# A change to a kernel

A Trainium2 kernel in raw Bass. Each change is traced through the code before it is run; then its result is given, and at the end why.

## The inputs

From the reference program:

~~~python
D_MODEL = 1024
BATCH = 1
SEQ = 512
DEPTH = 1
CHUNK = 64
D_MIX = D_MODEL
HEAD_DIM = 64
N_HEADS_A = 8
N_HEADS_B = 8
D_A = N_HEADS_A * HEAD_DIM
D_B = N_HEADS_B * HEAD_DIM
SG_BLOCK = 128
Q_BLOCK = 128
D_FF = 2816
CONV_W = 3
EPS = 1e-6
D_IN = 2 * D_A + 3 * D_B + N_HEADS_B
D_MIX_2 = D_MODEL
DN_WIDTH = D_MIX_2 // 2
DN_HEAD_K = 128
DN_HEAD_V = 128
DN_HEADS = DN_WIDTH // DN_HEAD_V
CONV_WIDTH = 4
DF_WIDTH = D_MIX_2 - DN_WIDTH
DF_HEAD_QK = 64
DF_HEAD_V = 2 * DF_HEAD_QK
DF_HEADS = DF_WIDTH // DF_HEAD_V
DN_QK = DN_HEADS * DN_HEAD_K
DN_V = DN_HEADS * DN_HEAD_V
DF_QK = DF_HEADS * 2 * DF_HEAD_QK
DF_V = DF_HEADS * DF_HEAD_V
COL_SIZES = (DN_QK, DN_QK, DN_V, DN_V, DN_HEADS, DN_HEADS, DF_QK, DF_QK, DF_V, DF_V)
IN_COLS = sum(COL_SIZES)
COL_OFFSETS = tuple(int(o) for o in np.cumsum(COL_SIZES)[:-1])
_drawn_inputs = setup_inputs
def setup_inputs(seed=0):
    out = dict(first_inputs(seed))
    for name, value in second_inputs(seed + 1).items():
        if name != "x":
            out[name + "_2"] = value
    return out
def setup_inputs(seed=0):
    import zlib
    import numpy as np
    out = dict(_drawn_inputs(seed))
    spreads = {}
    factors = {'norm_mix_g': 2.924,
     'sg_ln_g': 7.09,
     'norm_ffn_g': 4.031,
     'b_conv': 3.631,
     'dn_out_gain_2': 2.917,
     'q_gain_2': 7.882,
     'k_gain_2': 7.853,
     'lambda_q1_2': 6.177,
     'lambda_k1_2': 8.0,
     'df_out_gain_2': 3.71}
    for name, (base, spread) in spreads.items():
        noise = np.random.default_rng([zlib.crc32(name.encode()), seed]).standard_normal(out[name].shape)
        drawn = base * np.exp(spread * noise) if base else spread * noise
        out[name] = __import__('jax').numpy.asarray(drawn.astype(out[name].dtype))
    for name, factor in factors.items():
        out[name] = (out[name] * factor).astype(out[name].dtype)
    return out
~~~

## The kernel

This version passes the check below. Parts that the changes do not touch are left out, as marked.

~~~python
from contextlib import ExitStack
import numpy as np
import concourse.bass as bass
from concourse import mybir
F32 = mybir.dt.float32
F32R = mybir.dt.float32r
ALU = mybir.AluOpType
ACT = mybir.ActivationFunctionType
AX_X = mybir.AxisListType.X
P = 128
T = 512
D = 1024
KC = D // P
NB = T // P
HD = 64
CH = 64
FF = 2816
NFF = FF // P
EPS = 1e-6
NEG = -1e30
LEVELS = 6
LAMBDA_INIT = 0.2
U_VB = 0
U_VA = 4
U_F = 8
U_QK = 9
U_UA = 17
U_WO = 21
U_UP = 29
U_DN = U_UP + 2 * NFF
U_BA = U_DN + NFF
U_KQV = U_BA + 1
U_DFV = U_KQV + 12
U_DFQK = U_DFV + 4
U_Z = U_DFQK + 8
U_WO2 = U_Z + 8
UNITS = U_WO2 + 8
RING = 4
G_F = 0
G_QK = 1
G_UA = 9
G_WO = 13
G_UP = 21
G_DN = G_UP + 2 * NFF
G_BA = G_DN + KC
G_KQV = G_BA + 1
G_DFQK = G_KQV + 12
G_Z = G_DFQK + 8
G_WO2 = G_Z + 8
_at = 0
def _cols(n):
    global _at
    _at += n
    return _at - n
C_GMIX, C_GFFN, C_GFIN, C_GN2 = (_cols(KC) for _ in range(4))
C_SGG = _cols(4)
C_FCW = _cols(2 * NFF * 3)
C_FCB = _cols(2 * NFF)
C_DCW = _cols(12 * 4)
C_FB, C_ALOG, C_DTB, C_DNG, C_QG, C_KG, C_DFG = (_cols(1) for _ in range(7))
C_LAM = _cols(4)
NPAR = _at
K_ID, K_ONE, K_HALF, K_CAUSAL, K_GNEG, K_LV = 0, 128, 256, 384, 896, 1024
NCON = K_LV + 128 * LEVELS
# ... lines 65 to 75 left out
]
def _level(b, l):
    return [(what, (x, l)) for what in ("Y", "Z", "X") if l or what != "Z" for x in (b, b + 1)]
def _prepare(b):
    unit = [("dfqk", 2 * b + n) for n in range(4)]
    return ([("T", b), ("T", b + 1), unit[0]] + _level(b, 0) + _level(b, 1) + [unit[1]] + _level(b, 2)
            + [unit[2]] + _level(b, 3) + [unit[3]] + _level(b, 4) + _level(b, 5) + [("W", b), ("W", b + 1)])
def step(b, l):
    return (b // 2) * 2 * LEVELS + 2 * l + b % 2
def _projections():
    order = [("ba", 0)]
    for t in range(12):
        order.append(("kqv", t))
        if t == 0:
            order.append(("lam", 0))
        if 1 <= t <= 3:
            order.append(("rows", t - 1))
        if t == 5:
            order.append(("cols", 0))
        if t in (6, 10):
            order.append(("l2r", t // 4 - 1))
        if t >= 7:
            order.append(("l2b", t - 7))
        if 2 <= t <= 9:
            order.append(("l2s", t - 2))
    return order + [("l2b", 5), ("l2b", 6), ("l2b", 7), ("dfv", 0)]
MIX2_ORDER = (
    _projections() + _prepare(0) + _prepare(2)
    + [("A", 0), ("scan", 0), ("scan", 1), ("A", 1), ("scan", 2), ("B", 0), ("scan", 3), ("C", 0),
       ("A", 2), ("scan", 4), ("B", 1), ("scan", 5), ("C", 1), ("scan", 6),
       ("A", 3), ("scan", 7), ("B", 2), ("z", 0), ("C", 2), ("z", 1), ("B", 3), ("z", 2), ("C", 3),
       ("z", 3), ("z", 4), ("z", 5), ("z", 6), ("z", 7), ("silu", 0)]
    + [("out", t) for t in range(8)]
)
PCOL = [P * i * (i + 1) // 2 for i in range(NB)]
PALL = P * NB * (NB + 1) // 2
def build(nc, x_t, wstream, params, consts, sgw_t, sgb, out_t):
    with ExitStack() as ctx:
        here = [16512]
        def place(name, shape, dt, at=None):
            size = 4 * int(np.prod(shape[1:]))
            if at is None:
                at = here[0]
                here[0] += (size + 31) // 32 * 32
            return nc.alloc_sbuf_tensor_at(name, shape, dt, offset=at)
        def sem(name):
            return ctx.enter_context(nc.semaphore(name))
        X = place("X", [P, KC, T], F32)
        GH = place("GH", [P, KC, T], F32R)
        GL = place("GL", [P, KC, T], F32R)
        RAW = place("RAW", [P, RING, 1024], F32)
        HI = place("HI", [P, RING, 1024], F32R)
        LO = place("LO", [P, RING, 1024], F32R)
        CON = place("CON", [P, NCON], F32)
        PAR = place("PAR", [P, NPAR], F32)
        RB = place("RB", [P, T], F32)
        SM = place("SM", [P, 320], F32)
        arena = here[0]
        KB = 1024
        MT = place("MT", [P, 8, T], F32, arena)
        KT1 = place("KT1", [P, 4, T], F32, arena + 16 * KB)
        VB = place("VB", [P, NB, 512], F32, arena + 24 * KB)
        P1 = place("P1", [P, 2, PALL], F32, arena + 32 * KB)
        PT1 = place("PT1", [P, NB, T], F32, arena + 42 * KB)
        NCB = place("NCB", [P, 2, T], F32, arena + 50 * KB)
        NCD = place("NCD", [P, 2, T], F32, arena + 54 * KB)
        FR = place("FR", [P, 3, T], F32, arena + 58 * KB)
        SGW = place("SGW", [P, 8, P], F32, arena + 64 * KB)
        SGB = place("SGB", [P, 4, P], F32, arena + 68 * KB)
        VA = place("VA", [P, NB, 512], F32, arena + 70 * KB)
        SQV = place("SQV", [P, NB, 512], F32, arena + 78 * KB)
        MH = place("MH", [P, KC, T], F32R, arena + 64 * KB)
        ML = place("ML", [P, KC, T], F32R, arena + 80 * KB)
        AH = place("AH", [P, NFF, T], F32R, arena)
        AL = place("AL", [P, NFF, T], F32R, arena + 44 * KB)
        AB = place("AB", [P, 2, T + 2], F32, arena + 88 * KB)
        YC = place("YC", [P, 2, T], F32, arena + 88 * KB + 4128)
        SQ = place("SQ", [P, 2, T], F32, arena + 96 * KB + 96)
        ACC = SQ[:, 1, :]
        assert arena + 100 * KB + 96 <= 229368, arena
        SQB, ACCB = YC[:, 0, :], YC[:, 1, :]
        KT = place("KT", [P, 4, T], F32, arena)
        QT = place("QT", [P, 4, T], F32, arena + 8 * KB)
        VT = place("VT", [P, 4, T], F32, arena + 16 * KB)
        EG = place("EG", [P, 4, T], F32, arena + 24 * KB)
        AQK = place("AQK", [P, NB, 4, P], F32, arena + 32 * KB)
        KDEC = place("KDEC", [P, NB, 4, P], F32, arena + 40 * KB)
        TR = arena + 48 * KB
        NT = place("NT", [P, 2, 4, P], F32, TR)
        XI = place("XI", [P, 2, 4, P], F32, TR + 4 * KB)
        XT = place("XT", [P, 2, 4, P], F32, TR + 8 * KB)
        YM = place("YM", [P, 2, 4, P], F32, TR + 12 * KB)
        KBE = place("KBE", [P, 2, 4, P], F32, TR + 16 * KB)
        VBT = place("VBT", [P, 2, 4, P], F32, TR + 20 * KB)
        CB = place("CB", [P, 2, T + 4], F32, TR)
# ... lines 171 to 173 left out
        BR = place("BR", [P, T], F32, TR + 11 * KB)
        SQ2 = place("SQ2", [P, 2, T], F32, TR + 13 * KB)
        P0 = place("P0", [P, 2, PALL], F32, TR)
        PB = place("PB", [P, PALL], F32, TR + 10 * KB)
        PT2 = place("PT2", [P, NB, T], F32, TR + 15 * KB)
        DQ = place("DQ", [P, 4, T], F32, arena + 72 * KB)
        DK = place("DK", [P, 4, T], F32, arena + 80 * KB)
        DV = place("DV", [P, NB, 512], F32, arena + 88 * KB)
        RS = place("RS", [P, T], F32, arena + 96 * KB)
        SQD = place("SQD", [P, T], F32, arena + 96 * KB)
        QNW = place("QNW", [P, T], F32, arena + 98 * KB)
        ZT = place("ZT", [P, 8, T], F32, arena + 32 * KB)
        ST = place("ST", [P, 4, P], F32, arena + 96 * KB)
        SQO = place("SQO", [P, 8, T], F32, TR)
        PS = [ctx.enter_context(nc.psum_tensor(f"bank{b}", [P, 512], F32)) for b in range(8)]
        EPSC = SM[:, 0:4]
        RCOL = SM[:, 4:8]
        MX = SM[:, 8:24].rearrange("p (a b) -> p a b", a=2)
        SU = SM[:, 24:40].rearrange("p (a b) -> p a b", a=2)
        RC = SM[:, 40:56].rearrange("p (a b) -> p a b", a=2)
        LP, LE, NEGLAM = SM[:, 56:58], SM[:, 58:60], SM[:, 60:61]
        EA = SM[:, 61:62]
        S1 = SM[:, 62:64]
        LNS, LNV = SM[:, 64:96], SM[:, 96:128]
        COLS = SM[:, 128:192].rearrange("p (b q h) -> p b q h", b=NB, q=4)
        MXA = SM[:, 192:200]
        R1C, SS2C = SM[:, 272:276], SM[:, 276:280]
        GG = SM[:, 280:288]
        L2C = SM[:, 200:232].rearrange("p (t b) -> p t b", b=NB)
        OC = SM[:, 232:264].rearrange("p (t b) -> p t b", b=NB)
        QNC = SM[:, 264:272].rearrange("p (b h) -> p b h", h=2)
        IDENT, ONES, HALF = (CON[:, c:c + P] for c in (K_ID, K_ONE, K_HALF))
        CAUSAL = CON[:, K_CAUSAL:K_CAUSAL + 512]
        GNEG = CON[:, K_GNEG:K_GNEG + P]
        def level_mask(l):
            return CON[:, K_LV + P * l:K_LV + P * (l + 1)]
        def par(c, n=1, p0=0, p1=P):
            return PAR[p0:p1, c:c + n]
        def heads(ap):
            return ap.rearrange("p (h c) -> p h c", h=4)
# ... lines 214 to 221 left out
        r1_root, r1_made, r1_mm, ms_made = sem("r1_root"), sem("r1_made"), sem("r1_mm"), sem("ms_made")
        mh_made, ml_made = sem("mh_made"), sem("ml_made")
        rms_made, rcol_made, rb_mm, rb_ready = sem("rms_made"), sem("rcol_made"), sem("rb_mm"), sem("rb_ready")
        gh_made, gl_made, x_updated = sem("gh_made"), sem("gl_made"), sem("x_updated")
# ... lines 226 to 244 left out
        cv_a, cv_v, cv_s = sem("cv_a"), sem("cv_v"), sem("cv_s")
        cols_mm, cols_made, gcb_mm, gcb_made = (sem(n) for n in ("cols_mm", "cols_made", "gcb_mm", "gcb_made"))
        dfv_freed = sem("dfv_freed")
        l2_sq, l2_mm, l2_rt, l2_rc, l2_bc, l2_made = (
            sem(n) for n in ("l2_sq", "l2_mm", "l2_rt", "l2_rc", "l2_bc", "l2_made"))
# ... lines 250 to 263 left out
        def bank_of(g):
            return PS[g % 2]
# ... lines 266 to 268 left out
            def load(pair, slot):
                sp.dma_start(RAW[:, 2 * slot:2 * slot + 2, :],
                             wstream[pair].rearrange("p (a n) -> p a n", a=2)).then_inc(w_landed[slot], 16)
            def load_x(k):
                sp.dma_start(X[:, k, :], x_t[P * k:P * (k + 1), :]).then_inc(x_landed[k], 16)
# ... lines 274 to 291 left out
        def _(pool):
            def split(slot, done, unit):
                pool.wait_ge(w_landed[slot // 2], done)
                pool.tensor_tensor(HI[:, slot, :].rearrange("p (a n) -> p a n", n=P),
                                   RAW[:, slot, :].rearrange("p (a n) -> p a n", n=P),
                                   ONES.unsqueeze(1).to_broadcast([P, KC, P]), ALU.mult).then_inc(hi_made, 1)
                pool.wait_ge(hi_made, unit + 1)
                pool.tensor_tensor(LO[:, slot, :], RAW[:, slot, :], HI[:, slot, :].bitcast(F32),
                                   ALU.subtract).then_inc(unit_split, 1)
# ... lines 301 to 308 left out
        def _(pe):
            def three(out, w, x, k, first, last, flip=False):
                (wh, wl), (xh, xl) = w, x
                for n, (a, b) in enumerate(((wh, xh), (wh, xl), (wl, xh))):
                    if flip:
                        a, b = b, a
                    mm = pe.matmul(out, a, b, start=(first and n == 0), stop=(last and n == 2))
                return mm
            def ring(u, blk, n=P):
                s = u % RING
                return HI[:, s, n * blk:n * (blk + 1)], LO[:, s, n * blk:n * (blk + 1)]
            def product(u, g, made, m0, high=GH, low=GL, ks=range(KC)):
                pe.wait_ge(unit_split, u + 1)
                if g >= 2:
                    pe.wait_ge(gemm_freed, g - 1)
                for k in ks:
                    pe.wait_ge(made, m0 + k + 1)
                    mm = three(bank_of(g)[:, :], ring(u, k), (high[:, k, :], low[:, k, :]), k, k == 0, k == KC - 1)
                if k == KC - 1:
                    mm.then_inc(unit_done, 1)
            def product_tokens(u0, banks, split0):
                for u in range(u0, u0 + 4):
                    pe.wait_ge(unit_split, u + 1)
                    for kk in range(2):
                        k = 2 * (u - u0) + kk
                        pe.wait_ge(gl_made, split0 + k + 1)
                        for b in range(NB):
                            mm = three(PS[banks[b]][:, :], ring(u, kk, 512),
                                       (GH[:, k, P * b:P * (b + 1)], GL[:, k, P * b:P * (b + 1)]),
                                       k, k == 0, k == KC - 1, flip=True)
                    mm.then_inc(unit_done, 1)
            def token_sums(out, src, groups=ONES[:, 0:1]):
                n = groups.shape[1]
                for b in range(NB):
                    mm = pe.matmul(out[:, n * b:n * (b + 1)], src[:, P * b:P * (b + 1)], groups, start=True, stop=True)
                return mm
            def over_rows(out, column):
                for b in range(NB):
                    mm = pe.matmul(out[:, P * b:P * (b + 1)], column(b), IDENT, start=True, stop=True)
                return mm
            def sum_squares(n):
                pe.wait_ge(sq_added, KC * (n + 1))
                token_sums(PS[7], ACC).then_inc(ss_made, 1)
            def spread_rms(n):
                pe.wait_ge(rcol_made, n + 1)
                over_rows(PS[7], lambda b: RCOL[:, b:b + 1].to_broadcast([P, P])).then_inc(rb_mm, 1)
            pe.wait_ge(con_landed, 16)
            product_tokens(U_VB, (2, 3, 4, 5), 0)
            sum_squares(0)
            pe.wait_ge(rms_made, 1)
            spread_rms(0)
            pe.wait_ge(rb_ready, 1)
            product_tokens(U_VA, (6, 7, 0, 1), 0)
            pe.wait_ge(va_freed, 4)
# ... lines 363 to 378 left out
            def turn(h):
                for i in range(NB):
                    n = NB * h + i
                    pe.wait_ge(p_ready, n + 1)
                    if n >= 2:
                        pe.wait_ge(pt_freed, n - 1)
                    for j in range(i + 1):
                        mm = pe.transpose(PS[4 + n % 2][:, P * j:P * (j + 1)],
                                          P1[:, h % 2, PCOL[i] + P * j:PCOL[i] + P * (j + 1)], IDENT)
                    mm.then_inc(pt_mm, 1)
            def attend(h):
                pe.wait_ge(pt_freed, NB * (h + 1))
                if h % 2 == 0 and h >= 2:
                    pe.wait_ge(attended, h // 2)
                r = 64 * (h % 2)
                for j in range(NB):
                    mm = pe.matmul(PS[6][r:r + 64, P * j:T], VB[:, j, 64 * h:64 * (h + 1)], PT1[:, j, P * j:T],
                                   start=(j == 0), stop=(j == NB - 1))
                mm.then_inc(pv_made, 1)
            def gate(p):
                pe.wait_ge(vn_ready, 1)
                pe.wait_ge(sgw_masked, 1)
                pe.wait_ge(gemm_freed, G_WO)
                if p >= 2:
                    pe.wait_ge(gated, p - 1)
                for b in range(NB):
                    for e in range(2):
                        hh = 2 * p + e
                        mm = pe.matmul(PS[p % 2][64 * e:64 * e + 64, P * b:P * (b + 1)],
                                       VA[:, b, 64 * hh:64 * (hh + 1)], SGW[:, hh, :], start=True, stop=True)
                mm.then_inc(gate_mm, 1)
# ... lines 410 to 451 left out
                    if n % 8 == 7:
                        mm.then_inc(unit_done, 1)
                    elif c == NFF - 1:
                        mm.then_inc(down_done, 1)
            def lam():
                pe.wait_ge(lam_prod, 1)
                pe.matmul(PS[2][:, 0:2], ONES[0:64, :], LP[0:64, :], start=True, stop=True).then_inc(lam_mm, 1)
            def rows_to_columns():
                pe.wait_ge(rows_ready, 1)
                for b in range(NB):
                    mm = pe.transpose(PS[4][:, P * b:P * (b + 1)], RS[:, P * b:P * (b + 1)], IDENT)
                mm.then_inc(cols_mm, 1)
                for h in range(4):
                    if h >= 2:
                        pe.wait_ge(gcb_made, h - 1)
                    pe.matmul(PS[2 + h % 2][:, :], IDENT[0:4, h:h + 1].to_broadcast([4, P]), RS[0:4, :],
                              start=True, stop=True).then_inc(gcb_mm, 1)
            def head_sums(t):
                pe.wait_ge(l2_sq, t + 1)
                token_sums(PS[5][:, NB * t:NB * (t + 1)], SQ2[:, t % 2, :]).then_inc(l2_mm, 1)
            def spread_norm(t):
                pe.wait_ge(l2_rc, t // 4 + 1)
                if t >= 2:
                    pe.wait_ge(l2_made, t - 1)
                else:
                    pe.wait_ge(gcb_made, 4)
                over_rows(PS[2 + t % 2], lambda b: L2C[:, t, b:b + 1].to_broadcast([P, P])).then_inc(l2_bc, 1)
            def qk_sums(n):
                pe.wait_ge(qn_sq, n + 1)
                token_sums(bank_of(G_DFQK + n), SQD, HALF[:, 0:P:HD]).then_inc(qn_mm, 1)
            def spread_qk(n):
                pe.wait_ge(qn_wide, n + 1)
                over_rows(bank_of(G_DFQK + n), lambda b: QNW[:, P * b:P * (b + 1)]).then_inc(qn_bc, 1)
            def blk(b):
                return slice(P * b, P * (b + 1))
            def banks_for(b):
                return (PS[2 + 3 * (b % 2)], PS[3 + 3 * (b % 2)], PS[4 + 3 * (b % 2)])
            def token_major(b):
                A, B, C = banks_for(b)
                if b < 2:
                    pe.wait_ge(l2_made, 8)
                    pe.wait_ge(cv_s, 12)
                    pe.wait_ge(cols_made, 1)
                    pe.wait_ge(dfv_freed, 2)
                else:
                    pe.wait_ge(uw_made, 2 * (b - 1))
                for h in range(4):
                    mm = pe.transpose(A[:, blk(h)], KT[:, h, blk(b)], IDENT)
                mm.then_inc(tk_mm, 1)
                for h in range(4):
                    mm = pe.transpose(B[:, blk(h)], VT[:, h, blk(b)], IDENT)
                mm.then_inc(tv_mm, 1)
                for h in range(4):
# ... lines 505 to 510 left out
            def inverse_y(b, l):
                A = banks_for(b)[0]
                s = b % 2
                if l == 0:
                    pe.wait_ge(nt_made, b + 1)
                else:
                    pe.wait_ge(xi_made, step(b, l - 1) + 1)
                for h in range(4):
                    rhs = IDENT if l == 0 else XI[:, s, h, :]
                    mm = pe.matmul(A[:, blk(h)], NT[:, s, h, :], rhs, start=True, stop=True)
                mm.then_inc(y_mm, 1)
            def inverse_z(b, l):
                s = b % 2
                pe.wait_ge(ym_made, step(b, l) + 1)
                pe.wait_ge(xt_made, step(b, l - 1) + 1)
                for h in range(4):
                    mm = pe.matmul(banks_for(b)[1][:, blk(h)], XT[:, s, h, :], YM[:, s, h, :], start=True, stop=True)
                mm.then_inc(z_mm, 1)
            def inverse_x(b, l):
                pe.wait_ge(xi_made, step(b, l) + 1)
                if l >= 1:
                    pe.wait_ge(xt_made, step(b, l - 1) + 1)
                for h in range(4):
                    mm = pe.transpose(banks_for(b)[2][:, blk(h)], XI[:, b % 2, h, :], IDENT)
                mm.then_inc(xt_mm, 1)
            def solve(b):
                A, B, C = banks_for(b)
                s = b % 2
                pe.wait_ge(xt_made, step(b, LEVELS - 1) + 1)
                pe.wait_ge(vbt_made, b + 1)
                for h in range(4):
                    mm = pe.matmul(A[:, blk(h)], XT[:, s, h, :], VBT[:, s, h, :], start=True, stop=True)
                mm.then_inc(u_mm, 1)
                for h in range(4):
                    mm = pe.matmul(B[:, blk(h)], KBE[:, s, h, :], XT[:, s, h, :], start=True, stop=True)
                mm.then_inc(w_mm, 1)
# ... lines 547 to 567 left out
            def df_scores(h):
                pe.wait_ge(qn_made, 8)
                pe.wait_ge(uw_made, 8)
                for i in range(NB):
                    for c in range(2):
                        e = 2 * (NB * h + i) + c
                        if e >= 2:
                            pe.wait_ge(dexp, e - 1)
                        pe.matmul(PS[2 + c][:, 0:P * (i + 1)], DQ[64 * c:64 * c + 64, h, blk(i)],
                                  DK[64 * c:64 * c + 64, h, 0:P * (i + 1)], start=True, stop=True)\
                          .then_inc(ds_mm, 1)
            def df_turn(h):
                for i in range(NB):
                    n = NB * h + i
                    pe.wait_ge(dw_made, n + 1)
                    if n >= 1:
                        pe.wait_ge(dpt_freed, n)
                    for j in range(i + 1):
                        mm = pe.transpose(PS[4][:, blk(j)], P0[:, h % 2, PCOL[i] + P * j:PCOL[i] + P * (j + 1)], IDENT)
                    mm.then_inc(dpt_mm, 1)
            def df_attend(h):
                pe.wait_ge(dpt_freed, NB * (h + 1))
                if h >= 1:
                    pe.wait_ge(dpv_freed, h)
                for j in range(NB):
                    mm = pe.matmul(PS[5][:, P * j:T], DV[:, j, blk(h)], PT2[:, j, P * j:T],
                                   start=(j == 0), stop=(j == NB - 1))
                mm.then_inc(dpv_mm, 1)
            def out_sums(t):
                pe.wait_ge(o_sq, t + 1)
                token_sums(PS[4][:, NB * t:NB * (t + 1)], SQO[:, t, :]).then_inc(o_mm, 1)
            def spread_out(t):
                pe.wait_ge(o_rc, 1)
                if t >= 3:
                    pe.wait_ge(o_made, t - 2)
                over_rows(PS[(2, 3, 5)[t % 3]], lambda b: OC[:, t, b:b + 1].to_broadcast([P, P])).then_inc(o_bc, 1)
            for what, n in MIX2_ORDER:
                if what == "lam":
# ... lines 606 to 609 left out
                    pe.wait_ge(sqb_added, KC)
                    token_sums(PS[7][:, NB:2 * NB], ACCB).then_inc(ss_made, 1)
                elif what == "kqv":
                    product(U_KQV + n, G_KQV + n, gl_made, 2 * KC)
                    if n == 0:
                        spread_rms(2)
                        pe.wait_ge(r1_made, 1)
                        over_rows(PS[6], lambda b: R1C[:, b:b + 1].to_broadcast([P, P])).then_inc(r1_mm, 1)
                elif what == "cols":
                    rows_to_columns()
                elif what == "dfv":
                    pe.wait_ge(gemm_freed, G_DFQK)
                    pe.wait_ge(x_updated, KC)
                    product_tokens(U_DFV, (6, 7, 0, 1), 2 * KC)
                    pe.wait_ge(dfv_freed, 4)
                elif what == "l2s":
                    head_sums(n)
                elif what == "l2b":
                    spread_norm(n)
                elif what == "dfqk":
                    if n >= 1:
                        qk_sums(n - 1)
                    if n >= 2:
                        pe.wait_ge(qn_made, n - 1)
                    product(U_DFQK + n, G_DFQK + n, gl_made, 2 * KC)
# ... lines 635 to 669 left out
        def _(act):
# ... lines 671 to 674 left out
            def square_tile(n, k):
                if KC * n + k >= 1:
                    act.wait_ge(sq_added, KC * n + k)
                act.activation(SQ[:, 0, :], X[:, k, :], ACT.Square).then_inc(sq_made, 1)
            def root(n):
                act.wait_ge(ss_made, n + 1)
                act.activation(RCOL, PS[7][:, 0:NB], ACT.Sqrt, scale=1.0 / D, bias=EPSC[:, 0:1])\
                   .then_inc(rms_made, 1)
                act.wait_ge(rb_mm, n + 1)
                act.activation(RB[:, :], PS[7][:, :], ACT.Copy).then_inc(rb_ready, 1)
            def high(src, k, gain=None):
                act.activation(GH[:, k, :], src, ACT.Copy, scale=1.0 if gain is None else gain)\
                   .then_inc(gh_made, 1)
# ... lines 688 to 693 left out
            for e in range(2):
                act.dma_start(SGB[64 * e:64 * e + 64, :, :],
                              sgb[:, e, :].unsqueeze(0).to_broadcast([64, 4, P])).then_inc(sg_landed, 16)
            root(0)
            act.wait_ge(rcol_made, 1)
            act.wait_ge(unit_done, U_VB + 4)
            for b in range(NB):
                act.activation(VB[:, b, :], PS[2 + b][:, :], ACT.Copy, scale=RCOL[:, b:b + 1]).then_inc(vb_freed, 1)
            act.wait_ge(unit_done, U_VA + 4)
            for b, bank in enumerate((6, 7, 0, 1)):
                act.activation(VA[:, b, :], PS[bank][:, :], ACT.Gelu, scale=RCOL[:, b:b + 1]).then_inc(va_freed, 1)
            act.wait_ge(ln_centered, 1)
            act.activation(SQV[:, :, :], VA[:, :, :], ACT.Square).then_inc(ln_squared, 1)
            act.wait_ge(ln_summed, 1)
            act.activation(LNV, LNV, ACT.Sqrt, scale=1.0 / HD, bias=EPSC[:, 0:1]).then_inc(ln_root, 1)
# ... lines 709 to 714 left out
            for what, h in MIX1_ORDER:
                if what == "A":
                    act.wait_ge(ncb_mm, h + 1)
                    if h >= 2:
                        act.wait_ge(max_made, NB * (h - 1))
                    act.activation(NCB[:, h % 2, :], PS[7][:, :], ACT.Copy).then_inc(ncb_made, 1)
                    for i in range(NB):
                        s = NB * h + i
# ... lines 723 to 729 left out
                elif what == "B":
                    if h >= 1:
                        act.wait_ge(pv_made, h)
                    for i in range(NB):
                        n = NB * h + i
                        act.wait_ge(pt_mm, n + 1)
                        act.activation(PT1[:, 0:i + 1, P * i:P * (i + 1)],
                                       PS[4 + n % 2][:, 0:P * (i + 1)].rearrange("p (j c) -> p j c", c=P),
                                       ACT.Copy).then_inc(pt_freed, 1)
                elif what == "gelu":
                    for p in range(4):
                        act.wait_ge(gemm_freed, G_UA + p + 1)
                        act.activation(MT[:, p, :], MT[:, p, :], ACT.Gelu).then_inc(gelu_made, 1)
                elif what == "split":
                    if h < 4:
                        act.wait_ge(gated, 4)
                    else:
                        act.wait_ge(attended, h - 3)
                    act.activation(MH[:, h, :], MT[:, h, :], ACT.Copy).then_inc(mh_made, 1)
            for m in range(KC):
                act.wait_ge(gemm_freed, G_WO + m + 1)
# ... lines 751 to 753 left out
            def feed_forward(t):
                for gv in range(2):
                    act.wait_ge(gemm_freed, 2 * t + (G_UP + gv + 1))
                    act.activation(YC[:, gv, :], AB[:, gv, 2:T + 2], ACT.Identity,
                                   scale=PAR[:, bass.ds(6 * t + (C_FCW + 3 * gv + 2), 1)],
                                   bias=PAR[:, bass.ds(2 * t + (C_FCB + gv), 1)]).then_inc(conv_started, 1)
                act.wait_ge(conv_made, 2 * t + 1)
                act.activation(YC[:, 0, :], YC[:, 0, :], ACT.Silu).then_inc(silu_ff, 1)
                act.wait_ge(ff_made, t + 1)
                act.activation(AH[:, bass.ds(t, 1), :], YC[:, 0:1, :], ACT.Copy).then_inc(ah_made, 1)
            feed_forward(0)
            with act.Fori(1, NFF) as t:
# ... lines 766 to 769 left out
            for m in range(KC):
# ... lines 771 to 773 left out
                if m:
                    act.wait_ge(sqb_added, m)
                act.activation(SQB, X[:, m, :], ACT.Square, scale=par(C_GFIN + m)).then_inc(sqb_made, 1)
            act.wait_ge(ss_made, 4)
            act.activation(R1C, PS[7][:, 0:NB], ACT.Sqrt, scale=1.0 / D, bias=EPSC[:, 0:1]).then_inc(r1_root, 1)
            act.wait_ge(ms_made, 1)
            act.activation(RCOL, SS2C, ACT.Sqrt, scale=1.0 / D, bias=EPSC[:, 0:1]).then_inc(rms_made, 1)
            act.wait_ge(rb_mm, 3)
            act.activation(RB[:, :], PS[7][:, :], ACT.Copy).then_inc(rb_ready, 1)
            def rows(stage):
                if stage == 0:
                    act.activation(EA[0:4, :], par(C_ALOG, 1, 0, 4), ACT.Exp).then_inc(ba_a, 1)
                    act.wait_ge(ba_v, 1)
                    act.activation(R2[0:4, :], R1[0:4, :], ACT.Abs).then_inc(ba_a, 1)
# ... lines 788 to 792 left out
                elif stage == 1:
                    act.wait_ge(ba_v, 3)
                    act.activation(R3[32:36, :], RS[0:4, :], ACT.Exp).then_inc(ba_a, 1)
                    act.activation(RS[96:100, :], R1[0:4, :], ACT.Exp).then_inc(ba_a, 1)
            def tile_of(t):
                return (KT, QT, VT)[t // 4][:, t % 4, :]
            for what, n in MIX2_ORDER:
                if what == "lam":
                    act.wait_ge(lam_mm, 1)
                    act.activation(LE, PS[2][:, 0:2], ACT.Exp).then_inc(lam_exp, 1)
                elif what == "rows":
                    rows(n)
                elif what == "kqv":
                    act.wait_ge(gemm_freed, G_KQV + n + 1)
                    act.activation(tile_of(n), CB[:, n % 2, 3:T + 3], ACT.Copy,
                                   scale=par(C_DCW + 4 * n + 3)).then_inc(cv_a, 1)
                    act.wait_ge(cv_v, n + 1)
                    act.activation(tile_of(n), tile_of(n), ACT.Silu).then_inc(cv_s, 1)
                elif what == "cols":
                    for h in range(4):
                        act.wait_ge(gcb_mm, h + 1)
                        act.activation(EG[:, h, :], PS[2 + h % 2][:, :], ACT.Copy).then_inc(gcb_made, 1)
                elif what == "dfv":
                    act.wait_ge(rcol_made, 3)
                    act.wait_ge(unit_done, U_DFV + 4)
                    for b, bank in enumerate((6, 7, 0, 1)):
                        act.activation(DV[:, b, :], PS[bank][:, :], ACT.Copy, scale=RCOL[:, b:b + 1])\
                           .then_inc(dfv_freed, 1)
                elif what == "l2s":
                    act.wait_ge(cv_s, n + 1)
                    if n >= 2:
                        act.wait_ge(l2_mm, n - 1)
                    act.activation(SQ2[:, n % 2, :], tile_of(n), ACT.Square).then_inc(l2_sq, 1)
                elif what == "l2r":
                    act.wait_ge(l2_mm, 4 * n + 4)
                    act.activation(L2C[:, 4 * n:4 * n + 4, :],
                                   PS[5][:, 16 * n:16 * n + 16].rearrange("p (t b) -> p t b", b=NB), ACT.Sqrt,
                                   scale=1.0 if n == 0 else 128.0,
                                   bias=EPSC[:, 0:1] if n == 0 else EPSC[:, 1:2]).then_inc(l2_rt, 1)
                elif what == "dfqk" or (what == "A" and n == 0):
                    if what == "dfqk":
                        m = n - 1
                    else:
                        m = 7
                    if m >= 0:
                        tile = (DQ if m % 2 == 0 else DK)[:, m // 2, :]
                        act.wait_ge(gemm_freed, G_DFQK + m + 1)
                        if m >= 1:
                            act.wait_ge(qn_mm, m)
                        act.activation(SQD[:, :], tile, ACT.Square).then_inc(qn_sq, 1)
                        act.wait_ge(qn_mm, m + 1)
                        if m >= 1:
# ... lines 845 to 849 left out
                        act.activation(QNW[:, :].rearrange("p (b h c) -> p b h c", h=2, c=HD),
                                       QNC.unsqueeze(3).to_broadcast([P, NB, 2, HD]), ACT.Copy).then_inc(qn_wide, 1)
                elif what == "T":
                    act.wait_ge(d_made, n + 1)
                    act.activation(NT[:, n % 2, :, :], NT[:, n % 2, :, :], ACT.Exp).then_inc(d_exp, 1)
                    act.activation(EG[:, :, P * n:P * (n + 1)], EG[:, :, P * n:P * (n + 1)], ACT.Exp)\
                       .then_inc(eg_made, 1)
                elif what == "X":
                    b, l = n
                    act.wait_ge(xt_mm, step(b, l) + 1)
                    act.activation(XT[:, b % 2, :, :], heads(PS[4 + 3 * (b % 2)][:, :]), ACT.Copy)\
                       .then_inc(xt_made, 1)
                elif what == "W":
                    act.wait_ge(u_mm, n + 1)
                    act.activation(VT[:, :, P * n:P * (n + 1)], heads(PS[2 + 3 * (n % 2)][:, :]), ACT.Copy)\
                       .then_inc(uw_made, 1)
                    act.wait_ge(w_mm, n + 1)
# ... lines 867 to 873 left out
                elif what == "B":
                    if n >= 1:
                        act.wait_ge(dpv_mm, n)
                    for i in range(NB):
                        m = NB * n + i
                        act.wait_ge(dpt_mm, m + 1)
                        act.activation(PT2[:, 0:i + 1, P * i:P * (i + 1)],
                                       PS[4][:, 0:P * (i + 1)].rearrange("p (j c) -> p j c", c=P),
                                       ACT.Copy).then_inc(dpt_freed, 1)
                elif what == "C":
                    act.wait_ge(dpv_mm, n + 1)
                    act.activation(DQ[:, n, :], PS[5][:, :], ACT.Copy).then_inc(dpv_freed, 1)
                elif what == "silu":
                    for t in range(8):
# ... lines 888 to 891 left out
                    for t in range(8):
                        act.activation(SQO[:, t, :], (QT, DQ)[t // 4][:, t % 4, :], ACT.Square).then_inc(o_sq, 1)
                    act.wait_ge(unit_done, U_WO2)
                    act.wait_ge(o_mm, 8)
# ... lines 896 to 917 left out
        def _(dve):
            chain = [0]
            def then(ins):
                chain[0] += 1
                ins.then_inc(v_chain, 1)
                dve.wait_ge(v_chain, chain[0])
# ... lines 924 to 927 left out
            def low(src, k, n, gain=None):
                dve.wait_ge(gh_made, KC * n + k + 1)
                if gain is None:
                    dve.tensor_tensor(GL[:, k, :], src, GH[:, k, :].bitcast(F32), ALU.subtract).then_inc(gl_made, 1)
                else:
                    dve.scalar_tensor_tensor(GL[:, k, :], src, gain, GH[:, k, :].bitcast(F32),
                                             ALU.mult, ALU.subtract).then_inc(gl_made, 1)
            def add_square(n, k):
                dve.wait_ge(sq_made, KC * n + k + 1)
                if k == 0:
                    if n:
                        dve.wait_ge(ss_made, n)
                    dve.tensor_copy(ACC, SQ[:, 0, :]).then_inc(sq_added, 1)
                else:
                    dve.wait_ge(sq_added, KC * n + k)
                    dve.tensor_tensor(ACC, ACC, SQ[:, 0, :], ALU.add).then_inc(sq_added, 1)
            def invert_rms(n):
                dve.wait_ge(rms_made, n + 1)
                dve.reciprocal(RCOL, RCOL).then_inc(rcol_made, 1)
                dve.wait_ge(rb_ready, n + 1)
            def evacuate(g, unit, out, rows=P):
                dve.wait_ge(unit_done, unit + 1)
                dve.tensor_tensor(out, bank_of(g)[0:rows, :], RB[0:rows, :], ALU.mult).then_inc(gemm_freed, 1)
                dve.wait_ge(gemm_freed, g + 1)
# ... lines 952 to 959 left out
            def over_group(col):
                return col.unsqueeze(2).to_broadcast([P, 32, HD])
# ... lines 962 to 965 left out
            evacuate(G_F, U_F, FR[0:8, 0, :], 8)
            dve.tensor_scalar(FR[0:8, 0, :], FR[0:8, 0, :], par(C_FB, 1, 0, 8), None, ALU.add).then_inc(f_made, 1)
            dve.wait_ge(ln_squared, 1)
            dve.tensor_reduce(LNV, SQV[:, :, :].rearrange("p b (h d) -> p (b h) d", d=HD), AX_X, ALU.add)\
# ... lines 970 to 978 left out
            def biased_max(h, i):
                s = NB * h + i
                S = PS[2 + s % 2]
# ... lines 982 to 991 left out
            def normalise(h, i):
                e = h % 2
                p = P1[:, e, PCOL[i]:PCOL[i] + P * (i + 1)]
                dve.wait_ge(exp_made, NB * h + i + 1)
                then(dve.reciprocal(RC[:, e, i:i + 1], SU[:, e, i:i + 1]))
                dve.tensor_scalar(p, p, RC[:, e, i:i + 1], None, ALU.mult).then_inc(p_ready, 1)
# ... lines 998 to 1066 left out
            chain[0] += 2 * NFF
            dve.tensor_tensor(GG, par(C_GFIN, KC), par(C_GN2, KC), ALU.mult).then_inc(gg_made, 1)
            dve.wait_ge(gg_made, 1)
            for m in range(KC):
# ... lines 1071 to 1091 left out
            dve.tensor_tensor(RCOL, RCOL, R1C, ALU.mult).then_inc(rcol_made, 1)
            dve.wait_ge(rb_ready, 3)
            def rows(stage):
                if stage == 0:
                    dve.tensor_scalar(R1[0:4, :], BR[0:4, :], par(C_DTB, 1, 0, 4), None, ALU.add).then_inc(ba_v, 1)
                    then(dve.memset(RS[:, :], 0.0))
                elif stage == 1:
# ... lines 1099 to 1108 left out
                    then(dve.tensor_scalar(R3[32:36, :], R3[32:36, :], 1.0, None, ALU.add))
                    dve.reciprocal(RS[32:36, :], R3[32:36, :]).then_inc(ba_v, 1)
                    rows_by_chunk = RS[0:4, :].rearrange("p (c n) -> p c n", n=CH)
                    dve.tensor_tensor(R1[0:4, :].rearrange("p (c n) -> p c n", n=CH),
                                      rows_by_chunk[:, :, CH - 1:CH].to_broadcast([4, T // CH, CH]),
                                      rows_by_chunk, ALU.subtract).then_inc(ba_v, 1)
                else:
                    dve.wait_ge(ba_a, 7)
                    dve.wait_ge(ba_v, 3)
                    dve.tensor_tensor(RS[64:68, :], R3[32:36, :], RS[32:36, :], ALU.mult).then_inc(rows_ready, 1)
            def tile_of(t):
                return (KT, QT, VT)[t // 4][:, t % 4, :]
            def over_head(col):
                return col.unsqueeze(2).to_broadcast([P, 4, P])
            def block_inputs(b):
                s = b % 2
                A, B, C = (heads(PS[n + 3 * s][:, :]) for n in (2, 3, 4))
                cols = slice(P * b, P * (b + 1))
                dve.wait_ge(gcb_made, 4)
                dve.wait_ge(cols_made, 1)
                then(dve.tensor_tensor(NT[:, s, :, :], EG[:, :, cols], over_head(COLS[:, b, 0, :]), ALU.subtract))
# ... lines 1130 to 1141 left out
                dve.wait_ge(eg_made, b + 1)
                dve.tensor_tensor(QT[:, :, cols], QT[:, :, cols], EG[:, :, cols], ALU.mult).then_inc(qe_made, 1)
            def masked_y(b, l):
                A = PS[2 + 3 * (b % 2)]
                dve.wait_ge(y_mm, step(b, l) + 1)
                for h in range(4):
                    last = dve.scalar_tensor_tensor(YM[:, b % 2, h, :], A[:, P * h:P * (h + 1)],
                                                    COLS[:, b, 1, h:h + 1], level_mask(l), ALU.mult, ALU.mult)
                last.then_inc(ym_made, 1)
                if l == 0:
                    dve.wait_ge(ym_made, step(b, l) + 1)
                    dve.tensor_tensor(XI[:, b % 2, :, :], IDENT.unsqueeze(1).to_broadcast([P, 4, P]),
                                      YM[:, b % 2, :, :], ALU.subtract).then_inc(xi_made, 1)
            def next_inverse(b, l):
                dve.wait_ge(z_mm, (b // 2) * 2 * (LEVELS - 1) + 2 * (l - 1) + b % 2 + 1)
                dve.wait_ge(xi_made, step(b, l - 1) + 1)
                dve.tensor_tensor(XI[:, b % 2, :, :], XI[:, b % 2, :, :], heads(PS[3 + 3 * (b % 2)][:, :]),
                                  ALU.subtract).then_inc(xi_made, 1)
            def normalise_qk(m):
                tile = (DQ if m % 2 == 0 else DK)[:, m // 2, :]
                dve.wait_ge(qn_rt, m + 1)
                dve.reciprocal(QNC, QNC).then_inc(qn_rc, 1)
                dve.wait_ge(qn_bc, m + 1)
                dve.scalar_tensor_tensor(tile, tile, par(C_QG if m % 2 == 0 else C_KG), bank_of(G_DFQK + m)[:, :],
                                         ALU.mult, ALU.mult).then_inc(qn_made, 1)
            def masked_max(h, i, c):
                e = 2 * (NB * h + i) + c
                w = P * (i + 1)
                dve.wait_ge(ds_mm, e + 1)
                dve.tensor_tensor_reduce(PS[2 + c][:, 0:w], PS[2 + c][:, 0:w], CAUSAL[:, 512 - w:512], -1.0, 3e38,
                                         ALU.add, ALU.min, MX[:, h % 2, 2 * i + c:2 * i + c + 1]).then_inc(dmax, 1)
            def difference(h, i):
                cols = slice(PCOL[i], PCOL[i] + P * (i + 1))
                rc = RC[:, h % 2, 2 * i:2 * i + 2]
                dve.wait_ge(dexp, 2 * (NB * h + i) + 2)
                then(dve.reciprocal(rc, SU[:, h % 2, 2 * i:2 * i + 2]))
                dve.tensor_scalar(P0[:, h % 2, cols], P0[:, h % 2, cols], rc[:, 0:1], None, ALU.mult)
                then(dve.tensor_scalar(S1[:, 0:1], rc[:, 1:2], NEGLAM, None, ALU.mult))
                dve.scalar_tensor_tensor(P0[:, h % 2, cols], PB[:, cols], S1[:, 0:1], P0[:, h % 2, cols],
                                         ALU.mult, ALU.add).then_inc(dw_made, 1)
            for what, n in MIX2_ORDER:
                if what == "lam":
                    dve.tensor_tensor(LP[0:64, :], par(C_LAM, 2, 0, 64), par(C_LAM + 2, 2, 0, 64), ALU.mult)\
                       .then_inc(lam_prod, 1)
                    dve.wait_ge(lam_exp, 1)
                    dve.scalar_tensor_tensor(NEGLAM, LE[:, 1:2], -LAMBDA_INIT, LE[:, 0:1],
                                             ALU.add, ALU.subtract).then_inc(lam_made, 1)
                    dve.tensor_scalar(par(C_DFG), par(C_DFG), 1.0 - LAMBDA_INIT, None, ALU.mult)\
                       .then_inc(lam_made, 1)
                    dve.wait_ge(lam_made, 2)
                elif what == "ba":
                    evacuate(G_BA, U_BA, BR[0:36, :], 36)
                    then(dve.memset(CB[:, :, 0:3], 0.0))
                elif what == "rows":
                    rows(n)
                elif what == "kqv":
                    evacuate(G_KQV + n, U_KQV + n, CB[:, n % 2, 3:T + 3])
                    dve.wait_ge(cv_a, n + 1)
                    for j in (2, 1, 0):
                        tap = dve.scalar_tensor_tensor(tile_of(n), CB[:, n % 2, j:T + j], par(C_DCW + 4 * n + j),
                                                       tile_of(n), ALU.mult, ALU.add)
                        if j:
                            then(tap)
                    tap.then_inc(cv_v, 1)
                    if n == 0:
                        dve.wait_ge(r1_mm, 1)
                        for k in range(KC):
                            dve.scalar_tensor_tensor(X[:, k, :], X[:, k, :], par(C_GFIN + k), PS[6][:, :],
                                                     ALU.mult, ALU.mult).then_inc(x_updated, 1)
                elif what == "cols":
                    dve.wait_ge(cols_mm, 1)
                    dve.tensor_copy(COLS, PS[4][:, :].rearrange("p (b q r) -> p b q r", b=NB, q=4)[:, :, :, 0:4])\
                       .then_inc(cols_made, 1)
                elif what == "l2r":
                    dve.wait_ge(l2_rt, n + 1)
                    dve.reciprocal(L2C[:, 4 * n:4 * n + 4, :], L2C[:, 4 * n:4 * n + 4, :]).then_inc(l2_rc, 1)
                elif what == "l2b":
                    dve.wait_ge(l2_bc, n + 1)
                    dve.tensor_tensor(tile_of(n), tile_of(n), PS[2 + n % 2][:, :], ALU.mult).then_inc(l2_made, 1)
                elif what == "dfqk":
                    if n >= 1:
# ... lines 1223 to 1286 left out
def _tiles(w):
    k, n = w.shape
    return w.reshape(k // P, P, n // P, P).transpose(2, 1, 0, 3).reshape(n // P, P, 1024)
def _moving(w):
    return w.reshape(4, 2, P, 512).transpose(0, 2, 1, 3).reshape(4, P, 1024)
def _padded(parts):
    out = np.zeros((D, P), np.float32)
    for at, w in parts:
        out[:, at:at + w.shape[1]] = w
    return _tiles(out)
# ... lines 1297 to 1315 left out
    def columns(at, v):
        v = v.reshape(-1, P).T
        p[:, at:at + v.shape[1]] = v
# ... lines 1319 to 1338 left out
def kernel(**inputs):
# ... lines 1340 to 1351 left out
    args = [nc.dram_tensor(name, a.shape, F32, kind="ExternalInput").ap() for name, a in arrays.items()]
    args.append(nc.dram_tensor("out_t", (D, T), F32, kind="ExternalOutput").ap())
# ... lines 1354 to 1357 left out
~~~

## The check

Each version is built for the chip and then run in the instruction-level simulator with its race detector on. The run must end, and the outputs must be finite and agree with the reference within bounds. A version can fail by a data race, a semaphore race, a deadlock, NaN or inf, wrong values, a read of memory that it has not written, or a refusal by the build. The simulator fills memory that was never written with NaN and refuses most reads of bytes that still belong to an earlier tile. The race detector takes semaphore waits and drains, with what follows from them, as order. Queue order serves between TensorE's matmuls and transposes, except in the row-tile case below; on another engine it does not order a compute instruction's write after an earlier compute instruction's read, whatever the distance. It also counts as data races, when nothing orders them, two engines on one PSUM bank and 32-partition quadrant, reads included; two matmuls from different row tiles of one tiling mode into one bank and quadrant; and two Pool instructions in which different Q7 cores both read or both write the same 16 partitions, the cores being counted from each operand's start partition. A wait on an engine's compute instruction covers its earlier compute instructions. Most reads of SBUF or PSUM bytes last written under another tensor's name are refused, padding included.

## Change 1, to the kernel above

~~~diff
--- before.py
+++ after.py
@@ -85,19 +85,21 @@
 def _projections():
     order = [("ba", 0)]
     for t in range(12):
+        if t in (6, 10):
+            order.append(("l2r", t // 4 - 1))
         order.append(("kqv", t))
         if t == 0:
             order.append(("lam", 0))
         if 1 <= t <= 3:
             order.append(("rows", t - 1))
+        if 1 <= t <= 4:
+            order.append(("x2", t - 1))
         if t == 5:
             order.append(("cols", 0))
-        if t in (6, 10):
-            order.append(("l2r", t // 4 - 1))
+        if 2 <= t <= 9:
+            order.append(("l2s", t - 2))
         if t >= 7:
             order.append(("l2b", t - 7))
-        if 2 <= t <= 9:
-            order.append(("l2s", t - 2))
     return order + [("l2b", 5), ("l2b", 6), ("l2b", 7), ("dfv", 0)]
 MIX2_ORDER = (
     _projections() + _prepare(0) + _prepare(2)
@@ -461,10 +463,10 @@
                 for b in range(NB):
                     mm = pe.transpose(PS[4][:, P * b:P * (b + 1)], RS[:, P * b:P * (b + 1)], IDENT)
                 mm.then_inc(cols_mm, 1)
+                pe.wait_ge(x_updated, KC)
+                pe.wait_ge(rb_ready, 3)
                 for h in range(4):
-                    if h >= 2:
-                        pe.wait_ge(gcb_made, h - 1)
-                    pe.matmul(PS[2 + h % 2][:, :], IDENT[0:4, h:h + 1].to_broadcast([4, P]), RS[0:4, :],
+                    pe.matmul(PS[(2, 3, 6, 7)[h]][:, :], IDENT[0:4, h:h + 1].to_broadcast([4, P]), RS[0:4, :],
                               start=True, stop=True).then_inc(gcb_mm, 1)
             def head_sums(t):
                 pe.wait_ge(l2_sq, t + 1)
@@ -619,7 +621,7 @@
                     rows_to_columns()
                 elif what == "dfv":
                     pe.wait_ge(gemm_freed, G_DFQK)
-                    pe.wait_ge(x_updated, KC)
+                    pe.wait_ge(gcb_made, 4)
                     product_tokens(U_DFV, (6, 7, 0, 1), 2 * KC)
                     pe.wait_ge(dfv_freed, 4)
                 elif what == "l2s":
@@ -808,21 +810,21 @@
                                    scale=par(C_DCW + 4 * n + 3)).then_inc(cv_a, 1)
                     act.wait_ge(cv_v, n + 1)
                     act.activation(tile_of(n), tile_of(n), ACT.Silu).then_inc(cv_s, 1)
+                    if n < 8:
+                        act.wait_ge(cv_s, n + 1)
+                        if n >= 2:
+                            act.wait_ge(l2_mm, n - 1)
+                        act.activation(SQ2[:, n % 2, :], tile_of(n), ACT.Square).then_inc(l2_sq, 1)
                 elif what == "cols":
                     for h in range(4):
                         act.wait_ge(gcb_mm, h + 1)
-                        act.activation(EG[:, h, :], PS[2 + h % 2][:, :], ACT.Copy).then_inc(gcb_made, 1)
+                        act.activation(EG[:, h, :], PS[(2, 3, 6, 7)[h]][:, :], ACT.Copy).then_inc(gcb_made, 1)
                 elif what == "dfv":
                     act.wait_ge(rcol_made, 3)
                     act.wait_ge(unit_done, U_DFV + 4)
                     for b, bank in enumerate((6, 7, 0, 1)):
                         act.activation(DV[:, b, :], PS[bank][:, :], ACT.Copy, scale=RCOL[:, b:b + 1])\
                            .then_inc(dfv_freed, 1)
-                elif what == "l2s":
-                    act.wait_ge(cv_s, n + 1)
-                    if n >= 2:
-                        act.wait_ge(l2_mm, n - 1)
-                    act.activation(SQ2[:, n % 2, :], tile_of(n), ACT.Square).then_inc(l2_sq, 1)
                 elif what == "l2r":
                     act.wait_ge(l2_mm, 4 * n + 4)
                     act.activation(L2C[:, 4 * n:4 * n + 4, :],
@@ -1203,11 +1205,11 @@
                         if j:
                             then(tap)
                     tap.then_inc(cv_v, 1)
-                    if n == 0:
-                        dve.wait_ge(r1_mm, 1)
-                        for k in range(KC):
-                            dve.scalar_tensor_tensor(X[:, k, :], X[:, k, :], par(C_GFIN + k), PS[6][:, :],
-                                                     ALU.mult, ALU.mult).then_inc(x_updated, 1)
+                elif what == "x2":
+                    dve.wait_ge(r1_mm, 1)
+                    for k in (2 * n, 2 * n + 1):
+                        dve.scalar_tensor_tensor(X[:, k, :], X[:, k, :], par(C_GFIN + k), PS[6][:, :],
+                                                 ALU.mult, ALU.mult).then_inc(x_updated, 1)
                 elif what == "cols":
                     dve.wait_ge(cols_mm, 1)
                     dve.tensor_copy(COLS, PS[4][:, :].rearrange("p (b q r) -> p b q r", b=NB, q=4)[:, :, :, 0:4])\
~~~

### Trace

1. Hunks in order.
- `_projections`: `("l2r", 0)` and `("l2r", 1)` move ahead of `kqv` 6 and 10; `("x2", 0..3)` are added at t = 1..4; `l2s` moves ahead of `l2b`.
- `rows_to_columns`: waits on `x_updated` KC and `rb_ready` 3 are added, the inner `gcb_made` waits go, and the banks become 2, 3, 6, 7.
- PE `dfv`: `x_updated` KC is replaced by `gcb_made` 4.
- ACT `kqv`: for n < 8 the square into `SQ2[:, n % 2, :]` with `l2_sq` is done here.
- ACT `cols`: it reads banks 2, 3, 6, 7 into `EG`.
- ACT `l2s` branch is removed; its waits were `cv_s` n + 1 and `l2_mm` n - 1.
- DVE: the eight X updates leave `kqv` 0 for `x2`, two per item.

2. Order written out by hand. t=4: kqv4, x2 3, l2s2. t=5: kqv5, cols0, l2s3. t=6: l2r0, kqv6, l2s4. t=7: kqv7, l2s5, l2b0. t=9: kqv9, l2s7, l2b2. t=10: l2r1, kqv10, l2b3. Before the change, t=6 was kqv6, l2r0, l2s4.

3. Can ACT's early square deadlock? In `kqv` n it waits `l2_mm` n - 1, which is `head_sums(n-2)`, issued by PE at t = n after the product of n. For n=2 the wait is `l2_mm` 1: PE runs product 2, then `head_sums(0)`, which needs `l2_sq` 1 from ACT `kqv` 0. For n=5 the wait is `l2_mm` 4, and `head_sums(3)` stands after `cols` on PE. `rows_to_columns` waits `rows_ready` (DVE rows 2 at t=3), `x_updated` 8 (DVE x2 3 at t=4) and `rb_ready` 3 (ACT, before this list). None of these needs ACT past `kqv` 5. The old inner wait `gcb_made` would have needed ACT `cols`, after `kqv` 5, but it is gone. For n=7 the wait is `l2_mm` 6, from `head_sums(5)` at t=7, needing `l2_sq` 6 from ACT `kqv` 5. No cycle.

4. Is `l2r` satisfiable at its new place? ACT waits `l2_mm` 4 before `kqv` 6; `head_sums(3)` is at t=5. For l2r 1 it is 8, and `head_sums(7)` is at t=9. DVE waits `l2_rt`, which follows. Both counts are reached.

5. Is bank 6 free for `gcb`? DVE reads `PS[6]` in the eight `x2` instructions, two at each of t=1..4, each after `r1_mm` 1. PE waits `x_updated` KC before its first `gcb` matmul. `x_updated` appears at KC in the old `dfv` wait as well, but lines 998 to 1091 are partly unseen, so earlier increments cannot be counted. Independently of the count, `rows_ready` comes from DVE at t=3 and covers the x2 pairs 0 and 1 only. With the count as its name and old use suggest, the bank is ordered.

6. Bank 7: ACT's copy to `RB` increments `rb_ready` to 3, and PE waits for 3. The earlier sums in columns 0:NB of bank 7 were read into `R1C` by ACT, and `spread_rms(2)` waits `rcol_made` 3, whose DVE instruction follows `ms_made`. Closed.

7. Banks 2 and 3: `lam` read `PS[2]` on ACT; `rows_ready` is a DVE increment after DVE's `wait_ge(lam_exp, 1)`, so PE's write follows. `spread_norm(0)` and `(1)` wait `gcb_made` 4, and later ones wait `l2_made`. `dfv` writes banks 6 and 7 after `gcb_made` 4, so ACT's four reads are past.

8. X updates moved later. `GH` and `GL` are made from X before `kqv` 0, whose product waits `gl_made` up to 3*KC; `r1_mm` follows that product on PE, and `x2` waits `r1_mm`. Bank 6 at t=0..4 has no other printed writer. Closed.

9. SQ2 slots: square n overwrites slot n % 2 after `l2_mm` n - 1, the completion of `head_sums(n-2)`. The tile read follows `wait_ge(cv_s, n + 1)`. DVE rewrites tile 0 only in `l2b` 0, after `l2_bc`, which follows `l2_rc` 1, hence ACT's l2r 0 and its earlier squares. Tiles 4 to 7 need `l2_rc` 2. Slot reuse and tile rewrites are both ordered.

10. Bank 5, the sums themselves. Writers are on PE: `token_sums(PS[5][:, NB * t:NB * (t + 1)], ...)`. The reader is ACT: `PS[5][:, 16 * n:16 * n + 16]` in `l2r` n. Columns differ between 0:16 (l2r 0) and 16:20 (`head_sums(4)`), but the bank and all four quadrants are shared. What keeps `head_sums(4)` after ACT's l2r 0 read?
- Its only own wait is `pe.wait_ge(l2_sq, t + 1)`, that is 5.
- Before the change, the fifth `l2_sq` increment came from ACT's `l2s` 4, issued after `l2r` 0, so 5 covered the read.
- Now the fifth increment comes from ACT `kqv` 4, two tiles before l2r 0. The removed branch took that order with it.

11. Could something on PE at t=6 give the order indirectly? PE's list there is product kqv6, then `head_sums(4)`. The product waits `gemm_freed` g - 1 = G_KQV + 5, the evacuation of kqv4 by DVE, before DVE's l2r 0. `gl_made` is already complete. `unit_split` comes from Pool, which splits once the transfer has landed; its slot release lines are unseen, but slot reuse concerns unit_done of units four back, which PE itself signals. DVE's l2r 0 waits `l2_rt`, yet the first PE wait reaching past it is product 8 on `gemm_freed` of kqv6, or `l2_rc` 1 in `spread_norm(0)` at t=7. Both are after `head_sums(4)`, and `l2b` 0 is also after `head_sums(5)`. So `head_sums(4)` writes bank 5 with no order against ACT's read.

12. Does it count although columns are disjoint? The Trainium skill's PSUM page states that TensorE writing and ScalarE reading one bank and quadrant at the same time collide whichever bytes they touch, and asks for guarding by bank and quadrant. The check counts it too. `head_sums(5)` at t=7 has the same gap: `l2_sq` 6 comes from ACT `kqv` 5, before l2r 0.

13. l2r 1 reads bank 5 after `l2_mm` 8, when no further sums are due. The next bank 5 write is `token_major(1)`, after `l2_made` 8, which follows `l2_rc` 2. Only l2r 0 is exposed.

14. Weighing: the waits can all be met, and the relocated `gcb` banks are ordered on the printed lines. The missing order at bank 5 stands on every schedule as an unordered pair: ACT's Sqrt over columns 0:16 against PE's sums into 16:20. Values would probably be right in time, since a whole product lies between them. The forecast is a data race reported on PSUM bank 5.

Verdict before the run: it fails with a data race (chance of passing: 6 in 100).

### Result

The version failed with a data race.

~~~text
PsumBankConflict: PSUM bank conflict (core 0): PE WRITE(bank5) and the earlier Activation READ(bank5) both use PSUM bank 5, partitions 0-31, and nothing orders them: the earlier instruction is Activation instruction #285 and engine PE is only synchronized with Activation instructions through #277.
Prior Instruction I-5349 : ACT Activation wait:S[l2_mm]>=4 out=[dt.float32@SM_58_set+200:[[320, 128], [1, 16]]] in=[dt.float32@bank5_set:[[512, 128], [1, 16]], dt.float32@SM_58_set:[[320, 128], [1, 1]], 1, 0] func=ActivationFunctionType.Sqrt  update:S[l2_rt]++1
Current Instruction I-2694 :  PE Matmult wait:S[l2_sq]>=5 out=[dt.float32@bank5_set+16:[[512, 128], [1, 1]]] in=[dt.float32@CON_55_set+128:[[1792, 128], [1, 1]], dt.float32@SQ2_95_set:[[1024, 128], [1, 128]]] start_tensor_calc=True stop_tensor_calc=True tile_size=(128, 128) tile_position=(0, 0) 
~~~

## Trying a fix

Step 10 found it: PE's write at `bank5_set+16` is `head_sums(4)`, whose `l2_sq` 5 reaches only Activation #277, the square in `kqv` 4; #285 is `l2r` 0's Sqrt. Waiting for `l2_rt` 1 inside `head_sums` also covers `head_sums(5)` to `head_sums(7)`.

~~~diff
--- before.py
+++ after.py
@@ -471,4 +471,6 @@
             def head_sums(t):
                 pe.wait_ge(l2_sq, t + 1)
+                if t >= 4:
+                    pe.wait_ge(l2_rt, 1)
                 token_sums(PS[5][:, NB * t:NB * (t + 1)], SQ2[:, t % 2, :]).then_inc(l2_mm, 1)
             def spread_norm(t):
~~~

The Sqrt increments `l2_rt` after its read, so the wait orders all later sums behind it. It can be met: ACT reaches `l2r` 0 before `kqv` 6 and needs only `head_sums(3)`, issued at t=5. The second increment needs `l2_mm` 8, hence comes after these waits. The remaining risk is a second fault in the moved X updates, since earlier uses of `x_updated` are left out, or in later banks; that seems small. Chance of passing: 90 in 100.

The patched version passed the check.

The run confirms that the `l2_rt` wait closes the bank 5 pair and adds no deadlock; the patched version was not run on a chip. The patch cures the fault and gives up the overlap of `head_sums(4)` with `l2r` 0. At t = 5 to 7 the wait is already met. "needs only `head_sums(3)`" holds for the Sqrt's own wait: ACT's `cols` before it also needs `gcb_mm` 4. That `x_updated` has earlier uses was a guess at left-out lines.

## Why change 1 failed

The deciding rule, in the check and on the Trainium skill's PSUM page, is that two engines sharing a bank and quadrant must be ordered even with disjoint columns. In the passing kernel ACT ran `l2r` 0 and then `l2s` 4, so the increment that `head_sums(4)` waited for came after the read.

A chip is exposed too: an overlap raises `PSUM_COLLISION` and can corrupt the read. Whether the two would meet in time, with product 6 between, is not run.

The trace in hindsight. Steps 10 and 11 decided it.

Step 9 is false in "DVE rewrites tile 0 only in `l2b` 0": the three taps of `kqv` 0 also write `tile_of(n)`, though before the square, so its ordering result stands.

Step 5 rested on the unseen history of `x_updated`, and step 6 partly on left-out DVE lines, so step 14 claims too much in "ordered on the printed lines". Step 11 guessed at Pool's unseen slot release; the message confirms that nothing ordered the pair. The patched version keeps the moved banks 2, 3, 6 and 7, so its pass settles those doubts for the checker. The gap at `head_sums(5)`, named in step 12, is closed there as well.

To carry over. When a producer instruction moves earlier on its queue, list which earlier reads and writes its semaphore used to cover for the waiting engine. Check PSUM pairs by bank and quadrant, even where the columns are disjoint.
